# A change to a kernel

A Trainium2 kernel in raw Bass. Each change is traced through the code before it is run; then its result is given, and at the end why.

## The inputs

From the reference program:

~~~python
D_MODEL = 1024
BATCH = 1
SEQ = 256
DEPTH = 1
CHUNK = 64
POOL_GROUPS = 4
POOL_WINDOWS = (2, 4, 8, 16)
POOL_WIDTH = D_MODEL // 2
POOL_GROUP_DIM = POOL_WIDTH // POOL_GROUPS
SB_HEAD_DIM = 64
SB_HEADS = D_MODEL // 128
SB_WIDTH = SB_HEADS * SB_HEAD_DIM
SB_BLOCK = 128
MEM_LEN = 256
X_HEADS = 4
X_HEAD_DIM = D_MODEL // 16
X_WIDTH = X_HEADS * X_HEAD_DIM
N_BRANCHES = 3
D_FF = -(-8 * D_MODEL // (3 * 256)) * 256
RMS_EPS = 1e-6
IN_WIDTH = POOL_WIDTH + 3 * SB_WIDTH + X_WIDTH + N_BRANCHES * D_MODEL
HEAD_DIM = 64
MOBA_HEADS = 8
MOBA_BLOCK = 256
MOBA_TOPK = 3
DSA_HEADS = 8
DSA_MAX_TOPK = 256
IDX_HEADS = 8
IDX_DIM = 64
N_GROUPS = 4
EXPERTS_PER_GROUP = 8
N_EXPERTS = N_GROUPS * EXPERTS_PER_GROUP
EXPERT_TOPK = 2
EXPERT_FF = 512
DISPATCH_BLOCK = 256
Q_CHUNK = 128
ROPE_THETA = 10000.0
NEG = -1e30
MOBA_WIDTH = MOBA_HEADS * HEAD_DIM
DSA_WIDTH = DSA_HEADS * HEAD_DIM
IDX_SCALE = (IDX_HEADS * IDX_DIM) ** -0.5
IN_COLS = sum(IN_SIZES)
def setup_inputs(seed=0):
    out = dict(first_inputs(seed))
    for name, value in second_inputs(seed + 1).items():
        if name != "x":
            out[name + "_2"] = value
    return out
def setup_inputs(seed=0):
    import zlib
    import numpy as np
    out = dict(_drawn_inputs(seed))
    spreads = {}
    factors = {'pool_scale': 2.792,
     'norm_mem': 6.942,
     'norm_ffn_post': 3.063,
     'g_mix_2': 4.26,
     'g_ffn_2': 4.033,
     'b_group_2': 8.0,
     'b_expert_2': 16.01,
     'g_final_2': 8.093}
    for name, (base, spread) in spreads.items():
        noise = np.random.default_rng([zlib.crc32(name.encode()), seed]).standard_normal(out[name].shape)
        drawn = base * np.exp(spread * noise) if base else spread * noise
        out[name] = __import__('jax').numpy.asarray(drawn.astype(out[name].dtype))
    for name, factor in factors.items():
        out[name] = (out[name] * factor).astype(out[name].dtype)
    return out
~~~

## The kernel

This version passes the check below. Parts that the changes do not touch are left out, as marked.

~~~python
import numpy as np
import concourse.bass as bass
from concourse import mybir
F32 = mybir.dt.float32
F32R = mybir.dt.float32r
I32 = mybir.dt.int32
ACT = mybir.ActivationFunctionType
ALU = mybir.AluOpType
AX = mybir.AxisListType
P = 128
T = 256
TB = T // P
D = 1024
KC = D // P
# ... lines 15 to 19 left out
UC = 256
# ... lines 21 to 25 left out
GROUPS, PER_GROUP = 4, 8
EXPERTS = GROUPS * PER_GROUP
EFF = 512
SLOTS = 32
QUAD = 4
WINDOWS = (2, 4, 8, 16)
CAUSAL = P + T
TABLE = {}
# ... lines 34 to 77 left out
def unit_plan(a):
    units = []
    def add(name, w, c0, kc=KC, cols=UC, k0=0, **more):
# ... lines 81 to 210 left out
def layers_kernel(nc, a, table, windows, out):
# ... lines 212 to 234 left out
    o_at = at
# ... lines 236 to 239 left out
    gain_rows = [put(f"gain_row{i}", [P, D], F32) for i in range(2)]
# ... lines 241 to 243 left out
    ones = put("ones", [P, P], F32)
    stat = put("stat", [P, 8, 8], F32)
    sq_part = put("sq_part", [P, TB, 4], F32)
# ... lines 247 to 254 left out
    def const(name):
        lo, hi = TABLE[name]
        return tab[:, lo:hi]
    ident = const("ident")
    temp_at = arena_at + 4 * SLOT_B
    temp_end = arena_at + 12 * SLOT_B
    where = temp_at
# ... lines 262 to 291 left out
    where = heads_end
# ... lines 293 to 299 left out
    assert where == arena_at + 10 * SLOT_B
# ... lines 301 to 303 left out
    n3 = nc.alloc_sbuf_tensor_at("n3", [P, TB, D], F32, offset=o_at)
    assert TABLE["sin"][1] - TABLE["later"][0] == TB * D
    n3g = nc.alloc_sbuf_tensor_at("n3g", [P, TB, KC, P], F32, offset=tab_at + 4 * TABLE["later"][0])
    n3T = nc.alloc_sbuf_tensor_at("n3T", [P, KC, T], F32, offset=o_at + 8192)
    mo = split_at + 4 * SLOT_B
    def moe(name, shape, dt=F32, where=None):
        nonlocal mo
        size = -(-4 * int(np.prod(shape[1:])) // 32) * 32
        if where is None:
            where = mo
            mo += size
        assert mo <= split_end, name
        return nc.alloc_sbuf_tensor_at(name, shape, dt, offset=where)
    assert o_end - o_at >= 16384 + 4096
    y_quad = moe("y_quad", [P, D], where=o_at + 16384)
    logits = moe("logits", [P, TB, 36])
    exp_in = moe("exp_in", [P, TB, 36])
    exp_out = moe("exp_out", [P, TB, 36])
    masked_e = moe("masked_e", [P, TB, EXPERTS + 6])
    left_e = moe("left_e", [P, TB, EXPERTS + 6])
    top2 = moe("top2", [P, TB, 8])
    pick_g = moe("pick_g", [P, TB, GROUPS])
    r_s = moe("r_s", [P, 16, TB])
    chosen = moe("chosen", [P, TB, EXPERTS])
    gate_e = moe("gate_e", [P, TB, EXPERTS])
    rank = moe("rank", [P, TB, EXPERTS])
# ... lines 330 to 336 stand in the diff
    hid_T = moe("hid_T", [P, P])
    ps = nc.alloc_psum_tensor("ps", [P, 8, 512], F32)
    bank_of, bank_before = {}, {}
    turn, last_in = 0, {}
    for u, x in enumerate(units):
        if x["form"] == "F":
            continue
        bank = {"g": 0, "u": 1}.get(x["name"], turn % 2)
# ... lines 345 to 353 left out
    def sem(name):
        return nc.alloc_semaphore(name)
    landed = [sem(f"unit_landed{i}") for i in range(3)]
    hi_ready, lo_ready = sem("w_hi_ready"), sem("w_lo_ready")
    unit_done = sem("unit_done")
    out_act, out_dve = sem("unit_out_act"), sem("unit_out_dve")
    in_mem, in_rows, in_ident, in_table, in_win, in_mix = (
        sem(f"in_{n}") for n in ("mem", "rows", "ident", "table", "windows", "mix"))
    in_x = [sem("in_x0"), sem("in_x1")]
    in_gain = [sem("in_gain0"), sem("in_gain1")]
    h_ready, sq_ready, y_half, sq_half = sem("h_ready"), sem("sq_part_ready"), sem("ffn_y_half"), sem("ffn_sq_half")
    row_done, f_ready, xh_ready, x_ready = sem("rstd_row_done"), sem("x_f_ready"), sem("x_hi_ready"), sem("x_ready")
    half_ready, sig_ready = sem("minus_half_ready"), sem("gate_sigmoid")
    row_kept, gate2_scaled = sem("row_kept"), sem("gate2_scaled")
    gate_out, up_out = sem("ffn_gate_out"), sem("ffn_up_out")
    sum_ready, sum_hi, n3_ready = sem("merge_sum_ready"), sem("merge_hi"), sem("n3_ready")
    hg_ready, route_T, route_out = sem("hg_ready"), sem("route_T"), sem("route_out")
    vec_T = sem("vec_T")
    sq_done, mean_done, root_done, norm_T = (sem(n) for n in ("sq_done", "mean_done", "rstd_done", "norm_T"))
    pool_w, pool_mixed, pool_p, pool_out = (sem(n) for n in ("pool_w", "pool_mixed", "pool_p", "pool_out"))
    z_done, prep_done, exp_done, mid_ready, mid_done, expo_ready, a_done, right_ready, o_done, pair_out = (
        sem(n) for n in ("z_done", "prep_done", "exp_done", "mid_ready", "mid_done", "expo_ready", "a_done",
                         "right_ready", "o_done", "pair_out"))
    merged_ready = sem("merged_ready")
    act_hi, act_ready = sem("ffn_act_hi"), sem("ffn_act_ready")
    rot_done, rope_done, wi_T = sem("rot_done"), sem("rope_done"), sem("wi_out")
    ix_z, ix_relu, ix_acc = sem("index_z"), sem("index_relu"), sem("index_acc")
    act_chain, dve_chain = sem("act_chain"), sem("dve_chain")
    ones_ready = sem("ones_ready")
    in_route, count_done = sem("in_route"), sem("count_done")
    logit_done, route_sel, rank_done, passes_ready = (sem(n) for n in ("logit_done", "route_sel", "rank_done",
                                                                       "passes_ready"))
    landed_w = [[sem(f"{parity}_w{n}") for n in (1, 3, 2)] for parity in ("even", "odd")]
    first_half = [sem(f"first_half_w{n}") for n in (1, 3, 2)]
    in_third3 = [sem(f"third_w{n}_in") for n in (1, 3, 2)]
    route_in, route_exp = sem("route_in"), sem("route_exp")
    xg_part, hot_part, slot_moved = sem("xg_part"), sem("hot_part"), sem("slot_moved")
# ... lines 391 to 400 stand in the diff
        return sum((x["name"] in BY_VECTOR) == vector for x in units[:u + 1] if x["form"] != "F")
    def wait_out(eng, u):
        if units[u]["name"] in BY_VECTOR:
            eng.wait_ge(out_dve, outs(u, True))
        else:
            eng.wait_ge(out_act, outs(u, False))
    def kind(k):
        return "sb" if k < 8 else "x" if k < 12 else "moba" if k < 20 else "dsa"
# ... lines 409 to 422 left out
    norm_event, post_event, moe_event, last_event = (0, 1, 3, 5), (2, 4), 6, 7
# ... lines 424 to 433 left out
    def _(sp):
        def load(u):
            if u >= 3:
                sp.wait_ge(lo_ready, u - 2)
            kc, cols = units[u]["kc"], units[u]["cols"]
            dst = ring[:, u % 3, 0:kc * cols].rearrange("p (c n) -> p c n", c=kc)
            for c0, c1, src in units[u]["src"]:
                sp.dma_start(dst[:, :, c0:c1], src).then_inc(landed[u % 3], 16)
        for tb in range(TB):
            sp.dma_start(h[:, tb, :], a["x"][0, P * tb:P * tb + P, :]).then_inc(in_x[tb], 16)
        load(0)
        sp.wait_ge(in_rows, 80)
        load(1)
        sp.dma_start(mem_tok[:, :, :], a["mem"][0].rearrange("(b p) n -> p b n", p=P)).then_inc(in_mem, 16)
# ... lines 448 to 451 left out
        with sp.Fori(2, NF - 1) as i:
            addresses = [sp.snap(i * UC), sp.snap(i * UC + FF), sp.snap(i * 2 - 2)]
            freed = [sp.snap(i * 3 + (S2 - 3 + j - 2)) for j in range(3)]
            for j in range(3):
                s = (S2 + j) % 3
                sp.wait_ge(lo_ready, freed[j])
# ... lines 458 to 463 left out
                sp.dma_start(dst, src).then_inc(landed[s], 16)
# ... lines 465 to 467 left out
        def expert_load(e, places, which, landing):
            src = sources[which][:, bass.ds(e, 1), :, :].rearrange("p e c n -> p (e c) n")
            sp.dma_start(places[which], src).then_inc(landing, 16)
        def half_load(which, half):
            n = (KC, KC, 4)[which] // 2
            part = slice(n * half, n * half + n)
            landing = (first_half, landed_w[1])[half][which]
            sp.dma_start(odd_w[which][:, part, :], sources[which][:, 0, part, :]).then_inc(landing, 16)
        for u in range(S2 + 3 * (NF - 2), U):
            if u == second_merge + 2:
                sp.wait_ge(o_done, 20)
# ... lines 479 to 481 left out
            elif u >= out20:
                if u == out20:
                    sp.wait_ge(o_done, 28)
                which, half = divmod(u - out20, 2)
                half_load(1 + which, half)
            load(u)
        sp.wait_ge(merged_ready, 8)
        expert_load(1, even_w, 0, landed_w[0][0])
        sp.wait_ge(lo_ready, U)
        expert_load(1, even_w, 1, landed_w[0][1])
        expert_load(1, even_w, 2, landed_w[0][2])
        sp.wait_ge(unit_done, U)
        for which in range(3):
            expert_load(2, third_w, which, in_third3[which])
        for which in range(3):
            sp.wait_ge((e_w1, e_up, e_y)[which], 1)
            expert_load(3, odd_w, which, landed_w[1][which])
        def stream(pass_, lo_pair):
            with sp.Fori(lo_pair, EXPERTS // 2) as i:
                for odd in range(2):
                    e = sp.snap(i * 2 + odd)
                    used = sp.snap(i * 2 + (pass_ * EXPERTS + odd - 1))
                    for which in range(3):
                        sp.wait_ge((e_w1, e_up, e_y)[which], used)
                        expert_load(e, (even_w, odd_w)[odd], which, landed_w[odd][which])
        stream(0, 2)
        sp.wait_ge(passes_ready, 1)
        n_pass = sp.value_load(passes_i[0:1, 0:1], min_val=1, max_val=T // SLOTS)
        with sp.If(n_pass > 1):
            with sp.Fori(1, n_pass) as again:
# ... lines 512 to 518 stand in the diff
    def _(pool):
        nc.gpsimd.memset(minus_half[:, :], -0.5).then_inc(half_ready, 1)
        pool.wait_ge(half_ready, 1)
        def row_load(i, v):
            pool.dma_start(gain_rows[i][:, :], v.partition_broadcast(P)).then_inc(in_gain[i], 16)
        def inverse_root(n):
            pool.wait_ge(mean_done, n + 1)
            nc.gpsimd.tensor_tensor(stat[:, n, 6:8], stat[:, n, 2:4], minus_half[:, :], ALU.pow)\
                .then_inc(root_done, 1)
        rest = TABLE["ident"][1]
# ... lines 529 to 533 left out
        def add_up(layer):
            g, n, u0 = ((gates, 8, first["merge"]), (gates2, 8, second_merge))[layer]
            for j in range(4):
                for b in (1, 2)[:2 - layer]:
                    u = u0 + (4 + 2 * j + b - 1 if layer == 0 else 4 + j)
                    total = g[:, 2 * j:2 * j + 2, :].rearrange("p a b -> p (a b)")
                    part = g[:, n * b + 2 * j:n * b + 2 * j + 2, :].rearrange("p a b -> p (a b)")
                    pool.wait_ge(out_dve, outs(u, True))
                    done = (2 * j + b if layer == 0 else 8 + j + 1)
                    nc.gpsimd.tensor_tensor(total, total, part, ALU.add).then_inc(sum_ready, 1)
                    pool.wait_ge(sum_ready, done)
        row_load(0, a["norm_mix_post"][0])
        row_load(1, a["norm_ffn_post"][0])
        for c0, n, w, b in ((0, GROUPS, "w_group_2", "b_group_2"), (GROUPS, EXPERTS, "w_expert_2", "b_expert_2")):
# ... lines 548 to 557 left out
        for j in range(8):
# ... lines 559 to 561 left out
            part = gates2[:, 2 * j:2 * j + 2, :]
# ... lines 563 to 568 left out
    def _(pe):
        mm = nc.tensor.matmul
# ... lines 571 to 574 left out
        def unit(u):
            x = units[u]
            kc, cols, s = x["kc"], x["cols"], u % 3
# ... lines 578 to 592 left out
        def dense(x, bank, hi, lo, part_ready=None):
            kc, cols = x["kc"], x["cols"]
# ... lines 595 to 649 left out
        def row(n):
            pe.wait_ge(root_done, norm_event[n] + 1)
            for tb in range(TB):
                scale = stat[:, norm_event[n], 6 + tb:7 + tb].to_broadcast([P, P])
# ... lines 654 to 664 left out
        def norm(n):
# ... lines 666 to 676 left out
            if n == 0:
                pe.wait_ge(in_rows, 80)
                nc.tensor.transpose(ps[:, 7, 0:36], rows[:, :], ident[0:36, 0:36]).then_inc(vec_T, 1)
# ... lines 680 to 741 left out
        for step, *arg in plan:
# ... lines 743 to 805 left out
            elif step == "rope":
# ... lines 807 to 811 left out
                mm(ps[:, 7, 0:n], const("rotate"), prob_b[r % 2][:, 0:n], start=True, stop=True)\
                    .then_inc(rot_done, 1)
            elif step == "index":
                pe.wait_ge(rope_done, 3)
                for i in (arg[0], arg[0] + 1):
# ... lines 817 to 820 left out
                    mm(ps[:, bank, 0:P], q[:, 0:P], kk[:, 0:P], start=True, stop=True)
                    mm(ps[:, bank, P:CAUSAL], q[:, P:T], kk, start=True, stop=True).then_inc(ix_z, 1)
            elif step == "route":
# ... lines 824 to 827 left out
                for tb in range(TB):
                    for c in range(2):
                        last = nc.tensor.transpose(ps[:, 2 + r, T * c + P * tb:T * c + P * tb + P],
                                                   n3[:, tb, UC * r + P * c:UC * r + P * c + P], ident)
                last.then_inc(route_T, 1)
            elif step == "memory":
                if arg[0] == 0:
                    row(1)
            elif step in ("finish", "topk", "select", "sigmoid"):
                pass
# ... lines 838 to 851 stand in the diff
            if not looped:
                pe.wait_ge(n3_ready, 2)
# ... lines 854 to 866 stand in the diff
                if looped:
                    places, landing = (even_w, odd_w)[e % 2], landed_w[e % 2]
                    arrived = pe.snap(q * 32 + 8 * (e + e % 2))
                else:
                    places = (odd_w, even_w, third_w, odd_w)[e]
                    landing = (landed_w[1], landed_w[0], in_third3, landed_w[1])[e]
                    arrived = (16, 16, 16, 32)[e]
                done = pe.snap(e0 + e) if looped else e
                for n in range(2):
                    if not looped and e == 0:
                        pe.wait_ge(first_half[n], 16)
# ... lines 878 to 887 stand in the diff
                pe.wait_ge(e_hidT, done + 1)
                for b in range(4):
                    for g in range(4):
                        last = mm(ps[SLOTS * g:SLOTS * g + SLOTS, 7, 0:UC],
# ... lines 892 to 905 stand in the diff
        with pe.Fori(1, n_pass * (EXPERTS // QUAD)) as q:
            quad_body(q)
    @block.scalar
    def _(act):
        chain = [0]
        fn = nc.scalar.activation
        def link(ins):
            chain[0] += 1
            ins.then_inc(act_chain, 1)
            act.wait_ge(act_chain, chain[0])
        nc.scalar.add_instruction(mybir.InstLoadActFuncSet(act_func_set_id=EXP_AND_LN, ins=[], outs=[],
                                                           name=nc.get_next_instruction_name()))
        act.dma_start(ident, table[:, 0:P]).then_inc(in_ident, 16)
# ... lines 919 to 929 left out
        def split_one(u):
            x = units[u]
            n = x["kc"] * x["cols"]
# ... lines 933 to 935 left out
            fn(w_hi[:, u % 3, 0:n], ring[:, u % 3, 0:n], ACT.Copy).then_inc(hi_ready, 1)
        def split_ffn(i, j):
# ... lines 938 to 943 left out
            fn(w_hi[:, s, :], ring[:, s, :], ACT.Copy).then_inc(hi_ready, 1)
        copies = {"mk": mk, "q": q1, "k": k1, "xq": xq}
        tokens = {"mv": mv, "p": p_tok, "v": v1, "vb": vb, "va": va}
        def evacuate(u):
# ... lines 948 to 951 left out
            if name in copies:
                scale = 0.125 if name in ("q", "xq") else 1.0
                dst = copies[name][:, 2 * j:2 * j + 2, :].rearrange("p a b -> p (a b)")
                fn(dst, full, ACT.Copy, scale=scale).then_inc(out_act, 1)
            elif name in tokens:
# ... lines 957 to 960 left out
                else:
                    for tb in range(TB):
                        ins = fn(dst[:, tb, UC * j:UC * j + UC], full[:, UC * tb:UC * tb + UC], ACT.Copy,
                                 scale=stat[:, norm_event[3], 6 + tb:7 + tb])
                        link(ins) if tb == 0 else ins.then_inc(out_act, 1)
            elif name in ("gate", "gate2"):
                dst = (gates if name == "gate" else gates2)[:, 2 * j:2 * j + 2, :]
                fn(dst.rearrange("p a b -> p (a b)"), full, ACT.Copy).then_inc(out_act, 1)
            elif name == "kiwi":
                act.wait_ge(sq_done, 4)
                link(fn(score_b[0][0:8, 0:T], full[0:8, T:2 * T], ACT.Copy, scale=512.0 ** -0.5))
                fn(prob_b[0][:, 0:T], full[:, 0:T], ACT.Copy).then_inc(out_act, 1)
            elif name in ROPED:
# ... lines 974 to 976 left out
                fn(prob_b[r % 2][:, :], full, ACT.Copy).then_inc(out_act, 1)
            else:
                raise ValueError(name)
        def squares(event, src, ready, junk=junk):
            for tb in range(TB):
                ready(tb)
                ins = fn(junk[:, :], src[:, tb, :], ACT.Square, accum_out=stat[:, event, tb:tb + 1])
                link(ins) if tb == 0 else ins.then_inc(sq_done, 1)
        def norm_hi(n, g):
            act.wait_ge(f_ready, 4 * n + g + 1)
            fn((x_hi, o_hi)[n][:, 2 * g:2 * g + 2, :].rearrange("p a b -> p (a b)"),
               x_f[:, 2 * g:2 * g + 2, :].rearrange("p a b -> p (a b)"), ACT.Copy).then_inc(xh_ready, 1)
        def column_squares(src, j, count, junk=junk):
            for tb in range(TB):
                ins = fn(junk[:, 0:UC], src(tb), ACT.Square, accum_out=sq_part[:, tb, j:j + 1])
                link(ins) if tb == 0 else ins.then_inc(sq_ready, 1)
            act.wait_ge(sq_ready, count)
        def scores(k):
            s = k % 2
            if kind(k) == "sb":
# ... lines 997 to 1001 left out
                fn(score_b[s][:, 0:CAUSAL], score_b[s][:, 0:CAUSAL], ACT.Ln, bias=1.0).then_inc(exp_done, 1)
            else:
                act.wait_ge(prep_done, k - 7)
                scale = 1.0 if kind(k) == "x" else 0.125
                c = (0, T, 2 * T) if kind(k) == "x" else (0, P, CAUSAL)
                src = ps[:, 4 + s, :] if kind(k) == "x" else score_b[s]
                for tb in range(TB):
                    ins = fn(prob_b[s][:, c[tb]:c[tb + 1]], src[:, c[tb]:c[tb + 1]], ACT.Exp,
                             bias=softmax[:, 8 * s + tb:8 * s + tb + 1], scale=scale,
                             accum_out=softmax[:, 8 * s + 2 + tb:8 * s + 3 + tb])
                    link(ins) if tb == 0 else ins.then_inc(exp_done, 1)
        def middle(k):
            if k >= 12:
                act.wait_ge(mid_done, k + 1)
                fn(right_b[k % 2][:, 0:CAUSAL], ps[:, (6, 2)[k % 2], 0:CAUSAL], ACT.Copy).then_inc(right_ready, 1)
            if kind(k) == "sb":
                act.wait_ge(expo_ready, k + 1)
                fn(right_b[k % 2][:, 0:CAUSAL], expo_b[k % 2][:, 0:CAUSAL], ACT.Exp).then_inc(a_done, 1)
        used = 0
        for step, *arg in plan:
            if step == "norm" and arg[0] == 0:
                squares(norm_event[0], h, lambda tb: act.wait_ge(in_x[tb], 16))
# ... lines 1024 to 1033 left out
            elif step == "residual":
                if arg[0] == 1:
                    act.wait_ge(unit_done, G0 + 3 * NF)
                    for tb in range(TB):
                        if tb:
                            act.wait_ge(y_half, 2)
                        for half in range(2):
                            fn(junk[:, 0:512], ps[:, 4 + 2 * tb + half, :], ACT.Square,
                               accum_out=sq_part[:, tb, half:half + 1]).then_inc(sq_half, 1)
                            act.wait_ge(sq_half, 2 * tb + half + 1)
# ... lines 1044 to 1046 left out
                for g in range(4):
                    act.wait_ge(norm_T, 4 * n + g + 1)
                    for c in (2 * g, 2 * g + 1):
                        ins = fn(x_hi[:, c, :], ps[:, 2 + g, T * (c % 2):T * (c % 2) + T], ACT.Copy,
                                 scale=vec[:, gain_at[n] + c:gain_at[n] + c + 1])
                    ins.then_inc(xh_ready, 1)
# ... lines 1053 to 1074 left out
            elif step == "sigmoid":
# ... lines 1076 to 1079 left out
                for b, j in arg[1]:
                    part = g[:, 8 * b + 2 * j:8 * b + 2 * j + 2, :].rearrange("p a b -> p (a b)")
                    fn(part, part, ACT.Sigmoid).then_inc(sig_ready, 1)
            elif step == "finish":
# ... lines 1084 to 1086 left out
                fn(x_hi[:, 2 * j:2 * j + 2, :].rearrange("p a b -> p (a b)"),
                   g[:, 2 * j:2 * j + 2, :].rearrange("p a b -> p (a b)"), ACT.Copy).then_inc(sum_hi, 1)
            elif step == "row":
                pass
            elif step == "pool_window":
                act.wait_ge(pool_w, 1)
                for b in range(2):
                    ins = fn(mixed[:, 2 * b:2 * b + 2, :].rearrange("p a b -> p (a b)"), ps[:, 6 + b, :], ACT.Copy)
                    link(ins) if b == 0 else ins.then_inc(pool_mixed, 1)
# ... lines 1096 to 1100 left out
            elif step == "index":
                for i in (arg[0], arg[0] + 1):
# ... lines 1103 to 1105 left out
                    fn(score_b[i % 2][:, 0:CAUSAL], ps[:, 4 + i % 2, 0:CAUSAL], ACT.Relu).then_inc(ix_relu, 1)
            elif step == "ffn":
                def gate(i):
                    act.wait_ge(gate_out, i + 1)
                    fn(silu_g[:, :], silu_g[:, :], ACT.Silu).then_inc(out_act, 1)
# ... lines 1111 to 1121 left out
                used = G0 + 3 * NF
        act.wait_ge(root_done, moe_event + 1)
        for tb in range(TB):
            fn(n3g[:, tb, :, :], n3[:, tb, :].rearrange("t (p c) -> t c p", c=KC), ACT.Copy,
               scale=stat[:, moe_event, 6 + tb:7 + tb]).then_inc(n3_ready, 1)
        act.wait_ge(route_in, 1)
        fn(exp_out[:, :, :].rearrange("p a b -> p (a b)"), exp_in[:, :, :].rearrange("p a b -> p (a b)"), ACT.Exp)\
            .then_inc(route_exp, 1)
# ... lines 1130 to 1152 stand in the diff
        v = nc.vector
        def link(ins):
            chain[0] += 1
            ins.then_inc(dve_chain, 1)
            dve.wait_ge(dve_chain, chain[0])
        next_split = [0]
        def split(u):
            while next_split[0] <= min(u, U - 1):
                split_one(next_split[0])
                next_split[0] += 1
        def split_one(u):
            n = units[u]["kc"] * units[u]["cols"]
# ... lines 1165 to 1175 left out
        def flat(x):
            return x.rearrange("p a b -> p (a b)")
        def mean_square(event):
            v.tensor_scalar(stat[:, event, 2:4], stat[:, event, 0:2], 1.0 / D, EPS, ALU.mult, ALU.add)\
                .then_inc(mean_done, 1)
        def gather_squares(event, n):
            link(v.tensor_reduce(stat[:, event, 0:2], sq_part[:, :, 0:n], AX.X, ALU.add))
            mean_square(event)
            dve.wait_ge(root_done, event + 1)
        def take_row(n):
            dve.wait_ge(row_done, n + 1)
            ins = v.tensor_copy(rstd_row[:, :], ps[:, 6 if n < 2 else 2, 0:T])
            if n < 3:
                link(ins)
            else:
                ins.then_inc(row_kept, 1)
                dve.wait_ge(row_kept, 1)
        def norm_full(n, g):
            dve.wait_ge(norm_T, 4 * n + g + 1)
            for c in (2 * g, 2 * g + 1):
                gain = vec[:, gain_at[n] + c:gain_at[n] + c + 1]
                ins = v.scalar_tensor_tensor(x_f[:, c, :], ps[:, 2 + g, T * (c % 2):T * (c % 2) + T], gain,
                                             rstd_row[:, :], ALU.mult, ALU.mult)
                link(ins) if c % 2 == 0 else ins.then_inc(f_ready, 1)
        def norm_lo(n, g):
            dve.wait_ge(xh_ready, 4 * n + g + 1)
            part = slice(2 * g, 2 * g + 2)
# ... lines 1203 to 1208 left out
        def post(n):
# ... lines 1210 to 1212 left out
            else:
                dve.wait_ge(unit_done, G0 + 3 * NF)
                dve.wait_ge(in_gain[1], 16)
                for i, tb in enumerate((1, 0)):
                    if i:
                        dve.wait_ge(sq_half, 2)
                    for half in range(2):
                        v.tensor_tensor(y_tok[:, tb, 512 * half:512 * half + 512], ps[:, 4 + 2 * tb + half, :],
                                        gain_rows[1][:, 512 * half:512 * half + 512], ALU.mult).then_inc(y_half, 1)
# ... lines 1222 to 1224 left out
            def low(g):
                dve.wait_ge(xh_ready, 4 * (n + 2) + g + 1)
                for c in (2 * g, 2 * g + 1):
                    at_c = gain_at[n + 2] + c
                    ins = v.scalar_tensor_tensor(x_lo[:, c, :], ps[:, 2 + g, T * (c % 2):T * (c % 2) + T],
                                                 vec[:, at_c:at_c + 1], x_hi[:, c, :].bitcast(F32), ALU.mult,
                                                 ALU.subtract)
                ins.then_inc(x_ready, 1)
            for g in range(6):
                if g < 4:
                    cols = slice(UC * g, UC * g + UC)
                    for tb in range(TB):
                        v.scalar_tensor_tensor(h[:, tb, cols], y_tok[:, tb, cols],
                                               stat[:, post_event[n], 6 + tb:7 + tb], h[:, tb, cols], ALU.mult,
                                               ALU.add).then_inc(h_ready, 1)
                if g >= 2:
                    low(g - 2)
            dve.wait_ge(sq_done, n + 3)
            mean_square(norm_event[n + 2])
        columns = ((0, P), (P, CAUSAL))
        def maxima(k):
            kd, z, s = kind(k), ps[:, 4 + k % 2, :], k % 2
            dve.wait_ge(z_done, k + 1)
            if kd != "sb":
# ... lines 1249 to 1251 left out
                else:
                    hide = const("hide") if kd == "moba" else score[:, :]
                    for tb, (c0, c1) in enumerate(columns):
                        link(v.tensor_tensor_reduce(out=score_b[s][:, c0:c1], in0=z[:, c0:c1],
                                                    in1=hide[:, c0:c1], scale=1.0, scalar=-3e38, op0=ALU.add,
                                                    op1=ALU.max,
                                                    accum_out=softmax[:, 8 * s + 4 + tb:8 * s + 5 + tb]))
                v.tensor_scalar(softmax[:, 8 * s:8 * s + 2], softmax[:, 8 * s + 4:8 * s + 6],
                                -1.0 if kd == "x" else -0.125, None, ALU.mult).then_inc(prep_done, 1)
# ... lines 1261 to 1275 left out
        def weights(k):
            kd, z, s = kind(k), ps[:, 4 + k % 2, :], k % 2
            dve.wait_ge(exp_done, k + 1)
            if kd == "sb":
# ... lines 1280 to 1282 left out
                v.tensor_tensor(soft, soft, const("keep"), ALU.mult).then_inc(mid_ready, 1)
            else:
                cut = (0, T, 2 * T) if kd == "x" else (0, P, CAUSAL)
                link(v.reciprocal(softmax[:, 8 * s + 6:8 * s + 8], softmax[:, 8 * s + 2:8 * s + 4]))
                for tb in range(TB):
                    part = prob_b[s][:, cut[tb]:cut[tb + 1]]
                    ins = v.tensor_scalar(part, part, softmax[:, 8 * s + 6 + tb:8 * s + 7 + tb], None, ALU.mult)
                    link(ins) if tb == 0 else ins.then_inc(mid_ready, 1)
        def keep_past(k):
            if kind(k) == "sb":
                dve.wait_ge(a_done, k + 1)
                right = right_b[k % 2][:, 0:CAUSAL]
                v.tensor_tensor(right, right, const("keep"), ALU.mult).then_inc(right_ready, 1)
        def merge(u):
# ... lines 1297 to 1300 left out
            part = flat(g[:, n * b + 2 * j:n * b + 2 * j + 2, :])
            v.tensor_tensor(part, part, ps[:, bank_of[u], :], ALU.mult).then_inc(out_dve, 1)
        def finish(j, layer):
            count = 4 * layer + j + 1
            dve.wait_ge(sum_hi, count)
            v.tensor_tensor(flat(x_lo[:, 2 * j:2 * j + 2, :]), flat((gates, gates2)[layer][:, 2 * j:2 * j + 2, :]),
                            flat(x_hi[:, 2 * j:2 * j + 2, :]).bitcast(F32), ALU.subtract).then_inc(merged_ready, 1)
        roped = {"qi": qi, "kb": kb, "qb": qb, "ka": ka, "qa": qa}
        def rope(r, u):
# ... lines 1310 to 1316 left out
            v.tensor_tensor(dst, expo_b[s][:, 0:n], right_b[s][:, 0:n], ALU.add).then_inc(rope_done, 1)
        def ffn():
            def gate(i, done):
                dve.wait_ge(unit_done, done)
                if not (isinstance(i, int) and i == 0):
                    dve.wait_ge(act_hi, i)
                v.tensor_tensor(halves(silu_g[:, :]), halves(ps[:, 0, :]), row_twice, ALU.mult).then_inc(gate_out, 1)
# ... lines 1324 to 1354 left out
        v.memset(ones[:, :], 1.0).then_inc(ones_ready, 1)
        dve.wait_ge(ones_ready, 1)
        used = 0
        for step, *arg in plan:
            if step == "norm" and arg[0] == 0:
                dve.wait_ge(sq_done, 1)
# ... lines 1361 to 1372 left out
            elif step == "memory":
                g = arg[0]
                if g < 0:
                    dve.wait_ge(sq_done, 2)
# ... lines 1377 to 1398 left out
            elif step == "unit":
# ... lines 1400 to 1418 left out
                elif units[u]["name"] == "out2":
                    j = units[u]["j"]
                    dve.wait_ge(unit_done, u + 1)
                    part = h[:, :, UC * j:UC * j + UC]
# ... lines 1423 to 1428 left out
                    v.tensor_tensor(n3[:, :, UC * j:UC * j + UC], part, gain, ALU.mult).then_inc(hg_ready, 1)
            elif step == "pool_mix":
                dve.wait_ge(pool_p, 1)
                for g in range(4):
# ... lines 1433 to 1435 left out
                    ins = v.scalar_tensor_tensor(o_lo[:, g, :], src, gain, o_hi[:, g, :].bitcast(F32), ALU.mult,
                                                 ALU.subtract)
                    link(ins) if g < 3 else ins.then_inc(pool_out, 1)
# ... lines 1439 to 1454 left out
            elif step == "route":
                r = arg[0]
                dve.wait_ge(route_T, r + 1)
                v.tensor_copy(flat(n3T[:, 2 * r:2 * r + 2, :]), ps[:, 2 + r, :]).then_inc(route_out, 1)
            elif step == "rope":
                rope(*arg)
            elif step == "index":
                for i in (arg[0], arg[0] + 1):
                    dve.wait_ge(ix_relu, i + 1)
                    for tb, (c0, c1) in enumerate(columns):
                        w, src = index_w[:, tb, i:i + 1], score_b[i % 2][:, c0:c1]
                        if i == 0:
                            ins = v.tensor_scalar(score[:, c0:c1], src, w, None, ALU.mult)
                        else:
                            ins = v.scalar_tensor_tensor(score[:, c0:c1], src, w, score[:, c0:c1], ALU.mult, ALU.add)
                        link(ins) if tb == 0 else ins.then_inc(ix_acc, 1)
# ... lines 1471 to 1477 left out
            elif step == "select":
                link(v.tensor_scalar(score[:, :], work[:, :], TAKEN / 2, NEG, ALU.is_gt, ALU.mult))
                link(v.tensor_tensor(score[:, :], score[:, :], const("hide"), ALU.add))
        dve.wait_ge(hg_ready, 4)
        v.memset(masked_e[:, :, EXPERTS:], PAD)
        v.memset(top2[:, :, :], PAD)
        link(v.tensor_scalar(slot_no[:, :], const("slot"), 1.0, None, ALU.add))
# ... lines 1485 to 1488 left out
        for tb in range(TB):
            link(v.scalar_tensor_tensor(logits[:, tb, :], ps[:, 6 + tb, 0:36], stat[:, moe_event, 6 + tb:7 + tb],
                                        b_route[:, :], ALU.mult, ALU.add))
# ... lines 1492 to 1495 left out
        gmax, place, gsum, _, _, total, share = (r_s[:, i, :] for i in range(7))
        lg, le = logits[:, :, 0:GROUPS], logits[:, :, GROUPS:36]
        link(v.tensor_reduce(gmax, lg, AX.X, ALU.max))
        tt(pick_g[:, :, :], lg, wide(gmax, GROUPS), ALU.is_equal)
        tt(pick_g[:, :, :], pick_g[:, :, :], const("revg").unsqueeze(1).to_broadcast([P, TB, GROUPS]), ALU.mult)
        link(v.tensor_reduce(place, pick_g[:, :, :], AX.X, ALU.max))
        tt(pick_g[:, :, :], pick_g[:, :, :], wide(place, GROUPS), ALU.is_equal)
        link(v.tensor_scalar(pick_g[:, :, :], pick_g[:, :, :], 1.0, -NEG, ALU.subtract, ALU.mult))
        own = pick_g[:, :, :].unsqueeze(3).to_broadcast([P, TB, GROUPS, PER_GROUP])
        real = masked_e[:, :, 0:EXPERTS]
        tt(real.rearrange("p b (g e) -> p b g e", g=GROUPS), le.rearrange("p b (g e) -> p b g e", g=GROUPS), own,
           ALU.add)
        for tb in range(TB):
            link(v.max(best8[:, tb, :], masked_e[:, tb, 0:EXPERTS]))
        link(v.tensor_copy(top2[:, :, 0:2], best8[:, :, 0:2]))
        for tb in range(TB):
            link(v.match_replace(left_e[:, tb, :], top2[:, tb, :], masked_e[:, tb, :], TAKEN))
        v.tensor_scalar(chosen[:, :, :], left_e[:, :, 0:EXPERTS], TAKEN / 2 + PAD / 2, None, ALU.is_lt)\
            .then_inc(route_sel, 1)
        dve.wait_ge(route_sel, 1)
        tt(exp_in[:, :, 0:GROUPS], lg, wide(gmax, GROUPS), ALU.subtract)
# ... lines 1517 to 1523 stand in the diff
            link(v.tensor_reduce(gsum, exp_out[:, :, 0:GROUPS], AX.X, ALU.add))
            link(v.reciprocal(gsum, gsum))
            link(v.tensor_reduce(total, exp_out[:, :, GROUPS:36], AX.X, ALU.add))
            link(v.reciprocal(total, total))
            tt(gate_e[:, :, :], exp_out[:, :, GROUPS:36], wide(total, EXPERTS), ALU.mult)
            tt(gate_e[:, :, :], gate_e[:, :, :], chosen[:, :, :], ALU.mult)
            link(v.tensor_reduce(share, gate_e[:, :, :], AX.X, ALU.add))
            link(v.reciprocal(share, share))
            tt(share, share, gsum, ALU.mult)
# ... lines 1533 to 1539 stand in the diff
            dve.wait_ge(passes_ready, 1)
        def quad_body(q, i, again=None):
            looped = not isinstance(q, int)
            e0 = dve.snap(q * QUAD) if looped else 0
            at_e = dve.snap(i * QUAD) if looped else i * QUAD
            slots = slot_no[:, :].unsqueeze(1).to_broadcast([P, QUAD, SLOTS])
            if again is not None:
                dve.wait_ge(slot_moved, again)
            for tb in range(TB):
                mine = rank[:, tb, bass.ds(at_e, QUAD)].unsqueeze(2).to_broadcast([P, QUAD, SLOTS])
                hot = one_hot[:, tb, :].rearrange("p (e s) -> p e s", e=QUAD)
                v.tensor_tensor(hot, slots, mine, ALU.is_equal).then_inc(hot_part, 1)
                dve.wait_ge(hot_part, q * 2 + (tb + 1))
            if not looped:
                gate_weights()
            for tb in range(TB):
                hot = one_hot[:, tb, :].rearrange("p (e s) -> p e s", e=QUAD)
                gate = gate_e[:, tb, bass.ds(at_e, QUAD)].unsqueeze(2).to_broadcast([P, QUAD, SLOTS])
                ins = v.tensor_tensor(gated_hot[:, tb, :].rearrange("p (e s) -> p e s", e=QUAD), hot, gate, ALU.mult)
            ins.then_inc(hot_ready, 1)
# ... lines 1560 to 1586 stand in the diff
        n_pass = dve.value_load(passes_i[0:1, 0:1], min_val=1, max_val=T // SLOTS)
        with dve.If(n_pass > 1):
            with dve.Fori(1, n_pass) as again:
                v.tensor_scalar(slot_no[:, :], slot_no[:, :], float(SLOTS), None, ALU.add).then_inc(slot_moved, 1)
                with dve.Fori(0, EXPERTS // QUAD) as i:
# ... lines 1592 to 1605 stand in the diff
        "w_in_2", "w_proj_a_2", "w_proj_b_2", "w_out_2", "g_ffn_2", "w_group_2", "b_group_2", "w_expert_2",
        "b_expert_2", "w1_2", "w3_2", "w2_2", "g_final_2"]
def kernel(**inputs):
    import concourse.bacc as bacc
    from concourse.bass_utils import run_bass_kernel_spmd
    nc = bacc.Bacc("TRN2", target_bir_lowering=False, num_devices=1)
    arrays, aps = {}, {}
    for name in _INS:
# ... lines 1614 to 1623 left out
~~~

## The check

Each version is built for the chip and then run in the instruction-level simulator with its race detector on. The run must end, and the outputs must be finite and agree with the reference within bounds. A version can fail by a data race, a semaphore race, a deadlock, NaN or inf, wrong values, a read of memory that it has not written, or a refusal by the build. The simulator fills memory that was never written with NaN and refuses most reads of bytes that still belong to an earlier tile.

## Change 1, to the kernel above

~~~diff
--- before.py
+++ after.py
@@ -330,7 +330,8 @@
     slot_no = moe("slot_no", [P, SLOTS])
     one_hot = moe("one_hot", [P, TB, P])
     gated_hot = moe("gated_hot", [P, TB, P])
-    gate_T = moe("gate_T", [P, T])
+    gate_T = moe("gate_T", [P, QUAD, T], where=o_at + 16384)
+    y_part = moe("y_part", [P, 2, UC])
     xg = moe("xg", [P, KC, P])
     silu_e = moe("silu_e", [P, P])
     hid = moe("hid", [P, P])
@@ -391,10 +392,13 @@
     hot_ready, xg_done, xg_ready, gt_done, gt_ready = (sem(n) for n in ("hot_ready", "xg_done", "xg_ready",
                                                                         "gt_done", "gt_ready"))
     e_w1 = sem("e_w1")
-    e_up, e_silu, e_hid, e_hidT, e_y, e_yA, e_yD = (sem(n) for n in (
-        "e_up", "e_silu", "e_hid", "e_hidT", "e_y", "e_y_act", "e_y_dve"))
-    comb_done, comb_added = sem("comb_done"), [sem("comb_added0"), sem("comb_added1")]
-    fin_ready, fin_out = sem("final_ready"), sem("final_out")
+    e_up, e_silu, e_hid, e_hidT, e_y, e_yA = (sem(n) for n in (
+        "e_up", "e_silu", "e_hid", "e_hidT", "e_y", "e_y_act"))
+    gt_rest = sem("gt_rest")
+    sq_low, gain_high, sq_all = sem("final_sq_low"), sem("final_gain_high"), sem("final_sq_all")
+    comb_done = sem("comb_done")
+    fin_gain, fin_out = sem("final_gain"), sem("final_out")
+    fin_ready = [sem("final_ready0"), sem("final_ready1")]
     def landings(u):
         return 16 * sum(len(units[v]["src"]) for v in range(u % 3, u + 1, 3))
     def outs(u, vector):
@@ -512,7 +516,7 @@
                 stream(again, 0)
             sp.nop()
         for tb in range(TB):
-            sp.wait_ge(fin_ready, tb + 1)
+            sp.wait_ge(fin_ready[tb], 1)
             sp.dma_start(out[0, P * tb:P * tb + P, :], n3[:, tb, :]).then_inc(fin_out, 16)
         sp.wait_ge(fin_out, 32)
     @block.gpsimd
@@ -838,14 +842,17 @@
             else:
                 raise ValueError(step)
         route_logits(3)
-        for _ in range(16):
-            mm(ps[:, 2, 0:P], ones[:, :], ident, start=True, stop=True)
+        for g in range(4):
+            mm(ps[:, g, :].rearrange("p (a b) -> p a b", a=TB), ident, h[:, :, UC * g:UC * g + UC], start=True,
+               stop=True)
+        for _ in range(8):
+            mm(ps[:, 5, 0:P], ones[:, :], ident, start=True, stop=True)
         pe.wait_ge(route_sel, 1)
-        mm(ps[:, 1, 0:2 * EXPERTS], const("before"), chosen[:, :, :].rearrange("p b e -> p (b e)"), start=True,
+        mm(ps[:, 4, 0:2 * EXPERTS], const("before"), chosen[:, :, :].rearrange("p b e -> p (b e)"), start=True,
            stop=False)
-        mm(ps[:, 1, EXPERTS:2 * EXPERTS], ones[:, :], chosen[:, 0, :], start=False, stop=True).then_inc(rank_done, 1)
-        mm(ps[:, 5, 0:EXPERTS], ones[:, :], chosen[:, 0, :], start=True, stop=False)
-        mm(ps[:, 5, 0:EXPERTS], ones[:, :], chosen[:, 1, :], start=False, stop=True).then_inc(count_done, 1)
+        mm(ps[:, 4, EXPERTS:2 * EXPERTS], ones[:, :], chosen[:, 0, :], start=False, stop=True).then_inc(rank_done, 1)
+        mm(ps[:, 6, 0:EXPERTS], ones[:, :], chosen[:, 0, :], start=True, stop=False)
+        mm(ps[:, 6, 0:EXPERTS], ones[:, :], chosen[:, 1, :], start=False, stop=True).then_inc(count_done, 1)
         def quad_body(q):
             looped = not isinstance(q, int)
             e0 = pe.snap(q * QUAD) if looped else 0
@@ -854,13 +861,30 @@
             pe.wait_ge(hot_part, q * 2 + 2)
             for c in range(KC):
                 for tb in range(TB):
-                    last = mm(ps[:, 2 + c // 4, P * (c % 4):P * (c % 4) + P], n3g[:, tb, c, :],
+                    last = mm(ps[:, 4 + c // 4, P * (c % 4):P * (c % 4) + P], n3g[:, tb, c, :],
                               one_hot[:, tb, :], start=tb == 0, stop=tb == 1)
             last.then_inc(xg_done, 1)
-            pe.wait_ge(hot_ready, q + 1)
-            for tb in range(TB):
-                last = nc.tensor.transpose(ps[:, 0, P * tb:P * tb + P], gated_hot[:, tb, :], ident)
-            last.then_inc(gt_done, 1)
+            def spread_gates():
+                pe.wait_ge(hot_ready, q + 1)
+                for e in range(QUAD):
+                    for tb in range(TB):
+                        at_e = T * (e % 2) + P * tb
+                        for g in range(4):
+                            last = mm(ps[SLOTS * g:SLOTS * g + SLOTS, 4 + e // 2, at_e:at_e + P],
+                                      gated_hot[:, tb, SLOTS * e:SLOTS * e + SLOTS], ident, start=True, stop=True,
+                                      tile_position=(0, SLOTS * g))
+                last.then_inc(gt_done, 1)
+            def add_to_tokens(e):
+                if e == 0:
+                    pe.wait_ge(gt_ready, q + 1)
+                    pe.wait_ge(gt_rest, q + 1)
+                pe.wait_ge(e_yA, pe.snap(e0 + (e + 1)) if looped else e + 1)
+                for tb in range(TB):
+                    for g in range(4):
+                        part = slice(SLOTS * g, SLOTS * g + SLOTS)
+                        last = mm(ps[:, g, T * tb:T * tb + T], gate_T[part, e, P * tb:P * tb + P], y_part[part, e % 2, :],
+                                  start=False, stop=True, tile_position=(SLOTS * g, 0), skip_group_check=True)
+                last.then_inc(comb_done, 1)
             pe.wait_ge(xg_part, q + 1)
             pe.wait_ge(xg_ready, q + 1)
             for e in range(QUAD):
@@ -878,10 +902,14 @@
                     pe.wait_ge(landing[n], arrived)
                     for c in range(KC):
                         for g in range(4):
-                            last = mm(ps[SLOTS * g:SLOTS * g + SLOTS, 4 + e % 2, P * n:P * n + P],
+                            last = mm(ps[SLOTS * g:SLOTS * g + SLOTS, 6, P * n:P * n + P],
                                       xg[:, c, SLOTS * e:SLOTS * e + SLOTS], places[n][:, c, P * g:P * g + P],
                                       start=c == 0, stop=c == KC - 1, tile_position=(0, SLOTS * g))
                     last.then_inc((e_w1, e_up)[n], 1)
+                if e == 0:
+                    spread_gates()
+                else:
+                    add_to_tokens(e - 1)
                 if not looped and e == 0:
                     pe.wait_ge(first_half[2], 16)
                 pe.wait_ge(landing[2], arrived)
@@ -892,14 +920,7 @@
                                   hid_T[:, SLOTS * b:SLOTS * b + SLOTS], places[2][:, b, UC * g:UC * g + UC],
                                   start=b == 0, stop=b == 3, tile_position=(0, SLOTS * g))
                 last.then_inc(e_y, 1)
-            pe.wait_ge(gt_ready, q + 1)
-            pe.wait_ge(e_yA, e0 * 2 + 2 * QUAD)
-            pe.wait_ge(e_yD, e0 * 2 + 2 * QUAD)
-            for tb in range(TB):
-                for half in range(2):
-                    last = mm(ps[:, 2 * tb + half, :], gate_T[:, P * tb:P * tb + P],
-                              y_quad[:, 512 * half:512 * half + 512], start=True, stop=True)
-                last.then_inc(comb_done, 1)
+            add_to_tokens(QUAD - 1)
         quad_body(0)
         pe.wait_ge(passes_ready, 1)
         n_pass = pe.value_load(passes_i[0:1, 0:1], min_val=1, max_val=T // SLOTS)
@@ -1130,23 +1151,31 @@
         def quad_body(q):
             e0 = act.snap(q * QUAD) if not isinstance(q, int) else 0
             act.wait_ge(xg_done, q + 1)
-            fn(xg[:, 0:4, :].rearrange("p a b -> p (a b)"), ps[:, 2, :], ACT.Copy).then_inc(xg_part, 1)
-            act.wait_ge(gt_done, q + 1)
-            fn(gate_T[:, :], ps[:, 0, 0:T], ACT.Copy).then_inc(gt_ready, 1)
+            fn(xg[:, 0:4, :].rearrange("p a b -> p (a b)"), ps[:, 4, :], ACT.Copy).then_inc(xg_part, 1)
             for e in range(QUAD):
                 act.wait_ge(e_up, e0 + (e + 1))
-                fn(silu_e[:, :], ps[:, 4 + e % 2, 0:P], ACT.Silu).then_inc(e_silu, 1)
+                fn(silu_e[:, :], ps[:, 6, 0:P], ACT.Silu).then_inc(e_silu, 1)
+                if e == 0:
+                    act.wait_ge(gt_done, q + 1)
+                    fn(gate_T[:, 0:2, :].rearrange("p a b -> p (a b)"), ps[:, 4, :], ACT.Copy).then_inc(gt_ready, 1)
                 act.wait_ge(e_y, e0 + (e + 1))
-                for g in (0, 1):
-                    fn(y_quad[SLOTS * e:SLOTS * e + SLOTS, UC * g:UC * g + UC],
-                       ps[SLOTS * g:SLOTS * g + SLOTS, 7, 0:UC], ACT.Copy).then_inc(e_yA, 1)
+                fn(y_part[:, e % 2, :], ps[:, 7, 0:UC], ACT.Copy).then_inc(e_yA, 1)
         quad_body(0)
         act.wait_ge(passes_ready, 1)
         n_pass = act.value_load(passes_i[0:1, 0:1], min_val=1, max_val=T // SLOTS)
         with act.Fori(1, n_pass * (EXPERTS // QUAD)) as q:
             quad_body(q)
-        act.wait_ge(comb_done, n_pass * (EXPERTS // QUAD * TB))
-        squares(last_event, h, lambda tb: act.wait_ge(comb_added[tb], n_pass * (EXPERTS // QUAD)), y_quad)
+        act.wait_ge(comb_done, n_pass * EXPERTS)
+        for i in range(2):
+            if i:
+                act.wait_ge(gain_high, 1)
+            for tb in range(TB):
+                ins = fn(y_quad[:, 512 * i:512 * i + 512].rearrange("p (a b) -> p a b", a=2), ps[:, 2 * i:2 * i + 2, T * tb:T * tb + T],
+                         ACT.Square, accum_out=sq_part[:, tb, i:i + 1])
+                link(ins) if tb == 0 else ins.then_inc((sq_low, sq_all)[i], 1)
+        act.wait_ge(root_done, last_event + 1)
+        act.wait_ge(fin_gain, 1)
+        fn(n3[:, 0, :], n3[:, 0, :], ACT.Copy, scale=stat[:, last_event, 6:7]).then_inc(fin_ready[0], 1)
     @block.vector
     def _(dve):
         chain = [0]
@@ -1517,7 +1546,7 @@
         v.tensor_tensor(exp_in[:, :, GROUPS:36], real, wide(best8[:, :, 0], EXPERTS), ALU.subtract)\
             .then_inc(route_in, 1)
         dve.wait_ge(rank_done, 1)
-        link(v.scalar_tensor_tensor(flat(rank[:, :, :]), ps[:, 1, 0:2 * EXPERTS], 1.0, flat(chosen[:, :, :]), ALU.add,
+        link(v.scalar_tensor_tensor(flat(rank[:, :, :]), ps[:, 4, 0:2 * EXPERTS], 1.0, flat(chosen[:, :, :]), ALU.add,
                                     ALU.mult))
         def gate_weights():
             dve.wait_ge(route_exp, 1)
@@ -1533,7 +1562,7 @@
             tt(gate_e[:, :, :], gate_e[:, :, :], wide(share, EXPERTS), ALU.mult)
         def count_passes():
             dve.wait_ge(count_done, 1)
-            link(v.tensor_reduce(r_s[:, 8, 0:1], ps[:, 5, 0:EXPERTS], AX.X, ALU.max))
+            link(v.tensor_reduce(r_s[:, 8, 0:1], ps[:, 6, 0:EXPERTS], AX.X, ALU.max))
             link(v.tensor_scalar(exp_in[:, 0, 0:8], const("steps"), r_s[:, 8, 0:1], None, ALU.is_lt))
             link(v.tensor_reduce(r_s[:, 8, 1:2], exp_in[:, 0, 0:8], AX.X, ALU.add))
             v.tensor_copy(passes_i[:, :], r_s[:, 8, 1:2]).then_inc(passes_ready, 1)
@@ -1560,27 +1589,19 @@
             if not looped:
                 count_passes()
             dve.wait_ge(xg_done, q + 1)
-            v.tensor_copy(flat(xg[:, 4:8, :]), ps[:, 3, :]).then_inc(xg_ready, 1)
+            v.tensor_copy(flat(xg[:, 4:8, :]), ps[:, 5, :]).then_inc(xg_ready, 1)
             for e in range(QUAD):
                 done = dve.snap(e0 + (e + 1)) if looped else e + 1
                 dve.wait_ge(e_silu, done)
                 v.tensor_tensor(hid[:, :].rearrange("p (b i) -> p i b", b=4),
                                 silu_e[:, :].rearrange("p (i b) -> p i b", b=4),
-                                ps[:, 4 + e % 2, P:2 * P].rearrange("p (i b) -> p i b", b=4), ALU.mult)\
+                                ps[:, 6, P:2 * P].rearrange("p (i b) -> p i b", b=4), ALU.mult)\
                     .then_inc(e_hid, 1)
                 dve.wait_ge(e_hid, done)
                 v.transpose(hid_T[:, :], hid[:, :]).then_inc(e_hidT, 1)
-                dve.wait_ge(e_y, done)
-                for g in (2, 3):
-                    v.tensor_copy(y_quad[SLOTS * e:SLOTS * e + SLOTS, UC * g:UC * g + UC],
-                                  ps[SLOTS * g:SLOTS * g + SLOTS, 7, 0:UC]).then_inc(e_yD, 1)
-            for tb in range(TB):
-                dve.wait_ge(comb_done, q * 2 + (tb + 1))
-                for half in range(2):
-                    part = h[:, tb, 512 * half:512 * half + 512]
-                    ins = v.tensor_tensor(part, part, ps[:, 2 * tb + half, :], ALU.add)
-                ins.then_inc(comb_added[tb], 1)
-                dve.wait_ge(comb_added[tb], q + 1)
+                if e == 0:
+                    dve.wait_ge(gt_done, q + 1)
+                    v.tensor_copy(flat(gate_T[:, 2:4, :]), ps[:, 5, :]).then_inc(gt_rest, 1)
         quad_body(0, 0)
         with dve.Fori(1, EXPERTS // QUAD) as i:
             quad_body(i, i)
@@ -1592,14 +1613,22 @@
                     quad_body(dve.snap(again * (EXPERTS // QUAD) + i), i, again)
             dve.nop()
         dve.wait_ge(in_gain[1], 32)
-        for tb in range(TB):
-            link(v.tensor_tensor(n3[:, tb, :], h[:, tb, :], gain_rows[1][:, :], ALU.mult))
-        dve.wait_ge(sq_done, 5)
+        dve.wait_ge(comb_done, n_pass * EXPERTS)
+        for i in (1, 0):
+            if i == 0:
+                dve.wait_ge(sq_low, 1)
+            cols = slice(512 * i, 512 * i + 512)
+            for tb in range(TB):
+                ins = v.tensor_tensor(n3[:, tb, cols].rearrange("p (a b) -> p a b", a=2),
+                                      ps[:, 2 * i:2 * i + 2, T * tb:T * tb + T],
+                                      gain_rows[1][:, cols].rearrange("p (a b) -> p a b", a=2), ALU.mult)
+            ins.then_inc((fin_gain, gain_high)[i], 1)
+        dve.wait_ge(sq_all, 1)
+        dve.wait_ge(fin_gain, 1)
+        link(v.tensor_reduce(stat[:, last_event, 0:2], sq_part[:, :, 0:2], AX.X, ALU.add))
         mean_square(last_event)
         dve.wait_ge(root_done, last_event + 1)
-        for tb in range(TB):
-            v.tensor_scalar(n3[:, tb, :], n3[:, tb, :], stat[:, last_event, 6 + tb:7 + tb], None, ALU.mult)\
-                .then_inc(fin_ready, 1)
+        v.tensor_scalar(n3[:, 1, :], n3[:, 1, :], stat[:, last_event, 7:8], None, ALU.mult).then_inc(fin_ready[1], 1)
     block_cm.__exit__(None, None, None)
 _INS = ["x", "mem", "norm_mix_pre", "w_in", "w_pool_mix", "pool_scale", "w_pool_o", "w_sb_o", "norm_mem", "w_mem_kv",
         "w_x_o", "w_out", "norm_mix_post", "norm_ffn_pre", "w_ffn_in", "w_ffn_out", "norm_ffn_post", "g_mix_2",
~~~

### Trace

1. The diff in order.
- Allocation: `gate_T` becomes `[P, QUAD, T]` at `o_at + 16384`, over `y_quad`; `y_part` `[P, 2, UC]` is new.
- Semaphores: `e_yD` and `comb_added` go; `gt_rest`, `sq_low`, `gain_high`, `sq_all`, `fin_gain` and a two-element `fin_ready` come.
- SP: waits `fin_ready[tb]` at 1.
- PE before the quads: `h` through `ident` into banks 0-3; eight dummies in bank 5; rank in bank 4; counts in bank 6.
- PE quads: gather into banks 4, 5; gates spread into 4, 5; w1/w3 results in bank 6; `add_to_tokens` accumulates in banks 0-3.
- ACT: copies bank 4 to `xg`, bank 4 to `gate_T[:, 0:2]`, bank 7 to `y_part`; final squares come from PSUM; it scales `n3[:, 0]`.
- DVE: reads banks 4, 5, 6; copies `gate_T[:, 2:4]`; no longer adds to `h`; final gain multiply from PSUM.

2. Space. `gate_T` takes 4·256·4 = 4096 B, exactly the `assert o_end - o_at >= 16384 + 4096`. The split region loses 1024 B and gains 2048 B. Visible entries there: 864 + 640 + 64 + 32 + 128 + 768 + 128 + 2048 + 2048 (`y_part`) + 4096 + 1536 = 12352 B. `split_end` is left out. Growth is only 1024 B, so no fault is shown.

3. Residual load. Is `h` final when PE reads it? `hg_ready` is incremented by the `n3` multiply that reads the updated `h`. PE's transposes of `n3` for r = 3 come after all four of those multiplies. The wait lines inside "route" and `route_logits` are left out, but both read DVE-made data (`n3`, `n3T`), and `hg_ready` / `route_out` are the counters for it. The old dummies wrote bank 2 at the same point. Banks 0 and 1 held out2 results, which DVE consumed before `hg_ready`. Output `[P, 2, 256]` covers one 2 KiB bank each, so 512 columns × 4 quadrants get written bits.

4. Do those bits survive? The Trainium skill (PSUM) says any `first_mm` clears the whole bank on its quadrants. Later `start=True` writes: dummies bank 5, rank 4, counts 6, gather 4 and 5, spread 4 and 5, w1/w3 6, y 7. None is in banks 0-3. The old transpose into bank 0 and the old combine are removed. Each `start=False` write therefore adds to `h`.

5. Rank and counts. Bank 4 held the r = 2 transpose, copied by DVE before the logits. Rank: `start=True` over 64 columns, then 32 columns added. DVE reads bank 4 with a link before `hot_part`; PE's gather waits `hot_part` 2. Bank 6 held logits, read before `route_sel`, which PE waits for. Counts are read in `count_passes()`, before DVE's `xg_ready`; PE writes bank 6 at e = 0 only after `xg_ready` 1. Closed.

6. Gate spreading. For e = 0..3, tb = 0..1: bank 4 + e//2, column 256·(e%2) + 128·tb, so e = 3, tb = 1 lands at bank 5, 384:512. lhsT is `[128, 32]`, output is 32 partitions at 32g, matching column tile `(0, 32g)`. The flattened copies give `gate_T[p, e, t]` repeated in four quadrants. Banks 4 and 5 are free since PE waited `xg_part` and `xg_ready`. The next gather reuses them after `add_to_tokens(0)` waited both `gt_ready` and `gt_rest`.

7. Accumulation. `gate_T[part, e, ...]` is K = 32, M = 128; `y_part[part, e % 2, :]` is K = 32, N = 256. y writes quadrant g with output columns 256g on, and the sum goes to bank g at T·tb, the layout of the residual load. Do two row tiles meet in one bank? The skill warns of collisions for different row tiles in one bank; here bank g is written only by row tile g once the full-array load is over, and the intervening quad-0 waits separate that load from them. Closed.

8. Bank 6 is now single. PE at e = 1 writes it after waiting `e_hidT` 1 at e = 0; the transpose follows `e_hid`, which follows `e_silu`, so both readers are done. The same holds from e = 3 into the next quad. Bank 7: y(1) follows `add_to_tokens(0)`, which waited `e_yA` 1; y(0) of quad 1 follows the wait for 4. Closed.

9. Removed DVE wait on `e_y`: can `hid_T` be overwritten while PE reads it? DVE at e = 1 waits `e_silu` 2. ACT gives that only after `e_y` 1 and `e_up` 2, and PE issues w3 of e = 1 after y(0), with matmuls completing in order. That also orders `hid` against its transpose. `silu_e`: ACT waited `e_y` 1, which implies `e_hid` 1. Closed.

10. `y_part` slot 0 at e = 2: ACT waits `e_y` 3; PE ran adds 0 and 1 before y(2). `gate_T` of quad 1 is written after `gt_done` 2, behind `add_to_tokens(3)` of quad 0. `gated_hot` is rewritten after DVE waited `gt_done` 1; `one_hot` after `xg_done` 1. `xg` for quad 1 follows `xg_done` 2, after all quad 0 reads. Closed.

11. Deadlock in quad 0. PE: gather, w1/w3, spread (needs `hot_ready`, whose DVE path needs `route_exp`, given by ACT before its quad body), wait `e_hidT`. ACT: silu, then `gt_done`. DVE: hid, transpose, then `gt_done`, copy. PE: y(0), w1/w3 of e = 1, then waits `gt_ready`, `gt_rest`, `e_yA` 1; all follow from work already issued. Middle quad q = 3: `e_yA` waits 13..16 against increments 13..16. Last add of one pass brings `comb_done` to 8·4 = 32 = `n_pass * EXPERTS`; two passes give 64.

12. Final part. ACT squares banks 0, 1 while DVE multiplies banks 2, 3. DVE takes i = 0 after `sq_low`, ACT takes i = 1 after `gain_high`, so no bank is shared. No cycle: each first half is unconditional after `comb_done`. The junk `y_quad` overlies `gate_T`, whose last PE reads precede `comb_done`; the tb = 0 and tb = 1 junk writes are separated by `link`. Semaphores sit on DVE's second multiply, and the skill gives that queue strict FIFO.

13. Squares: `sq_part[:, tb, 0:2]` holds two halves of 512, each over two banks × 256 columns; the reduce after `sq_all` adds them. DVE's `sq_low` wait covers i = 0. `mean_square(7)` brings `mean_done` to 8, POOL answers `root_done` 8, ACT and DVE both wait for it. `n3[:, 0]` is scaled after `fin_gain` and `gain_high`; `n3[:, 1]` after `fin_gain` and `sq_all`, which follows `gain_high`. `sq_done` 5 no longer arrives, and its visible waiter is removed. Each multiply has only one PSUM tensor input.

14. Weighing: no fault found. The riskiest accesses are the `start=False` adds into banks 0-3, closed by moving every `start=True` to banks 4-7, and `hid_T` without the `e_y` wait, closed through `e_silu`. What remains is the builder's view of `tile_position=(SLOTS * g, 0)` with fp32 and the hidden `split_end`. The forecast is a pass.

Verdict before the run: it passes the check (chance of passing: 84 in 100).

### Result

The version passed the check. It also gave the right result on a Trainium2 chip.

## Why change 1 passed

A near version failed with a data race:

~~~text
PsumBankConflict: PSUM bank conflict (core 0): DVE READ(ps) and the earlier PE WRITE(ps) both use PSUM bank 7, partitions 0-31, and nothing orders them: the earlier instruction is PE instruction #4766 and engine DVE is only synchronized with PE instructions through #4756.
Prior Instruction I-4871 :  PE Matmult out=[dt.float32@ps_set+3712:[[4096, 128], [1, 128]]] in=[dt.float32@tab_59_set:[[2380, 128], [1, 128]], dt.float32@ones_61_set:[[128, 128], [1, 128]]] start_tensor_calc=True stop_tensor_calc=True tile_size=(128, 128) tile_position=(0, 0) 
[cut]
~~~

From that version to this one:

~~~diff
--- before.py
+++ after.py
@@ -847,5 +847,5 @@
                stop=True)
         for _ in range(8):
-            mm(ps[:, 7, P:2 * P], ones[:, :], ident, start=True, stop=True)
+            mm(ps[:, 5, 0:P], ones[:, :], ident, start=True, stop=True)
         pe.wait_ge(route_sel, 1)
         mm(ps[:, 4, 0:2 * EXPERTS], const("before"), chosen[:, :, :].rearrange("p b e -> p (b e)"), start=True,
@@ -1171,5 +1171,5 @@
                 act.wait_ge(gain_high, 1)
             for tb in range(TB):
-                ins = fn(y_quad[:, 0:512].rearrange("p (a b) -> p a b", a=2), ps[:, 2 * i:2 * i + 2, T * tb:T * tb + T],
+                ins = fn(y_quad[:, 512 * i:512 * i + 512].rearrange("p (a b) -> p a b", a=2), ps[:, 2 * i:2 * i + 2, T * tb:T * tb + T],
                          ACT.Square, accum_out=sq_part[:, tb, i:i + 1])
                 link(ins) if tb == 0 else ins.then_inc((sq_low, sq_all)[i], 1)
~~~

The easiest place to break is the eight filler matmuls ahead of `pe.wait_ge(route_sel, 1)`. Before them, ahead of the four residual-load matmuls into banks 0-3, PE finishes the logits, and DVE reads these as `ps[:, 6 + tb, 0:36]`, so from banks 6 and 7. Nothing makes PE wait for that read until `route_sel`. The fillers must therefore avoid both banks.

The near version wrote `ps[:, 7, P:2 * P]`. Its start, 7·512 + 128, is the 3712 in the message, and the operands are the table and `ones`. The message names only a DVE read of `ps` in bank 7; the `tb = 1` logits read is the likely one. The columns are disjoint, but the Trainium skill makes bank × quadrant the unit of collision.

`mm(ps[:, 5, 0:P], ...)` removes the pair. Bank 5 last held the `r = 3` transpose, copied by DVE with `route_out`; PE's wait for it is in left-out lines, and the pass agrees with it. The counts reach bank 6 only after `route_sel`, and `y` reaches bank 7 later still.

The other differing line gives each `i` its own junk columns. Before, ACT's first `i = 1` write followed the last `i = 0` write with only `gain_high` between, which DVE raises before waiting `sq_low`. That overlap is likely a second race; the cut message does not show it.

Accumulation holds because no later `start=True` targets banks 0-3.

The trace in hindsight. The forecast was right. Step 4 (no later `start=True` in banks 0-3) and steps 7 to 11 carried it. 

Two gaps remain. Step 5 said "Bank 6 held logits" and left out bank 7, also read through `6 + tb`; it never tested the fillers in bank 5 against the `r = 3` transpose. Step 12 ordered the junk writes by `tb`, not across `i`, where `512 * i` keeps them apart.

Step 2's sum recounts to 12352 B. `split_end` there, and the waits behind step 3's residual load, were left out; the passing build and run settle both. The fp32 `tile_position` doubt is settled by the same build and by the correct chip run.

To carry over. When filler matmuls or scratch writes move to another PSUM bank, expand every indexed read such as `6 + tb` still pending on the other engines, and find the wait that orders it before the write; disjoint columns of one bank do not help.
